# A change to a kernel

A Trainium2 kernel in Tile. Each change is traced through the code before it is run; then its result is given, and at the end why.

## The inputs

From the reference program:

~~~python
D_MODEL = 1024
BATCH = 1
SEQ = 512
DEPTH = 2
HG_HEADS = 4
HG_DIM = 128
HG_WIDTH = HG_HEADS * HG_DIM
HG_CHUNK = 64
NSA_HEADS = 8
NSA_KV_HEADS = 2
NSA_GROUP = NSA_HEADS // NSA_KV_HEADS
NSA_DIM = 64
NSA_WIDTH = NSA_HEADS * NSA_DIM
NSA_KV_WIDTH = NSA_KV_HEADS * NSA_DIM
CMP_LEN = 32
CMP_STRIDE = 16
CMP_HIDDEN = 256
SLC_LEN = 64
SLC_TOP = 16
SLC_QBLOCK = 32
WINDOW = 512
SWA_QBLOCK = 128
N_BRANCH = 3
MIX_WIDTH = HG_WIDTH + NSA_WIDTH
D_FF = ((8 * D_MODEL + 3 * 256 - 1) // (3 * 256)) * 256
ROPE_THETA = 10000.0
RMS_EPS = 1e-6
NEG = -1e30
FORCED_SCORE = 1e9
IN_SPLITS = (HG_WIDTH, HG_WIDTH, HG_WIDTH, HG_WIDTH, NSA_WIDTH,
             NSA_KV_WIDTH, NSA_KV_WIDTH, NSA_KV_WIDTH, NSA_KV_WIDTH, NSA_KV_WIDTH, NSA_KV_WIDTH,
             NSA_HEADS * N_BRANCH)
IN_WIDTH = sum(IN_SPLITS)
IN_SPLIT_POINTS = tuple(int(v) for v in np.cumsum(IN_SPLITS)[:-1])
DEPTH_2 = 1
HEAD_DIM = 64
FOX_HEADS = 8
FOX_WIDTH = FOX_HEADS * HEAD_DIM
DIFF_HEADS = 4
def setup_inputs(seed=0):
    out = dict(first_inputs(seed))
    for name, value in second_inputs(seed + 1).items():
        if name != "x":
            out[name + "_2"] = value
    return out
def setup_inputs(seed=0):
    import zlib
    import numpy as np
    out = dict(_drawn_inputs(seed))
    spreads = {}
    factors = {'hg_lb_logits': 5.621,
     'q_gain': 4.261,
     'k_gain': 4.115,
     'cmp_pe_k': 3.168,
     'g_mix_2': 3.455,
     'b_fgate_2': 4.58,
     'lambda_q2_2': 3.255,
     'lambda_k2_2': 8.0,
     'g_diff_sub_2': 7.875,
     'g_cross_2': 8.0,
     'g_mem_2': 8.0,
     'g_ffn_2': 2.915,
     'b_group_2': 8.0,
     'b_expert_2': 8.0,
     'g_final_2': 2.757}
    for name, (base, spread) in spreads.items():
        noise = np.random.default_rng([zlib.crc32(name.encode()), seed]).standard_normal(out[name].shape)
        drawn = base * np.exp(spread * noise) if base else spread * noise
        out[name] = __import__('jax').numpy.asarray(drawn.astype(out[name].dtype))
    for name, factor in factors.items():
        out[name] = (out[name] * factor).astype(out[name].dtype)
    return out
~~~

## The kernel

This version passes the check below. Parts that the changes do not touch are left out, as marked.

~~~python
import math
import numpy as np
import concourse.bass as bass
import concourse.tile as tile
from concourse import mybir
from concourse._compat import with_exitstack
F32 = mybir.dt.float32
F32R = mybir.dt.float32r
BF = mybir.dt.bfloat16
I32 = mybir.dt.int32
AF = mybir.ActivationFunctionType
OP = mybir.AluOpType
# ... lines 13 to 20 stand in the diff
D = 1024
DEPTH = 2
FF = 2816
NE = 32
CAP = 64
NEG = -1.0e30
_CONST_COLS = {}
_EARLY = ("rot", "blk64", "cmpmask", "vblk", "lmask", "cos", "sin", "sgn", "freq")
def _constants():
    cols, parts, at = _CONST_COLS, [], 0
    def add(name, a):
        nonlocal at
        a = np.asarray(a, np.float32).reshape(128, -1)
        cols[name] = (at, a.shape[1])
        at += a.shape[1]
        parts.append(a)
    p = np.arange(128)
    add("ident", np.eye(128))
# ... lines 39 to 56 left out
    for i, h in enumerate((1, 2, 4, 8, 16, 32)):
        tc_ = np.arange(64)
        t = (tc_ // h) * 2 * h + h + tc_ % h
        same = p[:, None] // (2 * h) == t[None, :] // (2 * h)
# ... lines 61 to 84 left out
    a, at = [], 0
# ... lines 86 to 101 left out
def _col(v):
    return v.reshape(-1, 128).T
def _params(x):
    cols, parts, at = _PAR_COLS, [], 0
# ... lines 106 to 111 left out
    for l in range(DEPTH):
# ... lines 113 to 118 left out
        for w in "kv":
            add(f"pe_{w}{l}", np.tile(x[f"cmp_pe_{w}"][l].T, (2, 1)))
# ... lines 121 to 126 left out
    wr = np.concatenate([x["w_group_2"][0], x["w_expert_2"][0]], 1)
    add("w_route", wr.reshape(8, 128, 36).transpose(1, 0, 2))
# ... lines 129 to 137 left out
def _layout(inp):
    x = {k: np.asarray(v) for k, v in inp.items()}
    o = {}
    o["xT"] = np.ascontiguousarray(x["x"][0].T.reshape(8, 128, T).transpose(1, 0, 2))
    o["memT"] = np.ascontiguousarray(x["mem_2"][0].T.reshape(8, 128, 256).transpose(1, 0, 2))
# ... lines 143 to 151 left out
    o["g_final"] = x["g_final_2"].reshape(1, D)
# ... lines 153 to 155 left out
    for l in range(DEPTH):
# ... lines 157 to 164 left out
        wo.append(np.concatenate([_flat(_chunks(x["w_out"][l][a:a + 512], range(0, D, 128))) for a in (0, 512)]))
        f = x["w_ffn_in"][l]
        fi.append(_chunks(f, [s for j in range(22) for s in (128 * j, FF + 128 * j)]))
        fo.append(_flat(_chunks(x["w_ffn_out"][l], range(0, D, 128))))
# ... lines 169 to 177 left out
    o["bbr"] = np.ascontiguousarray(np.stack([_flat(_chunks(x[n][0], range(0, D, 128))) for n in ("w_branch_a_2", "w_branch_b_2")]))
    o["bwo"] = np.ascontiguousarray(_chunks(x["w_out_2"][0], range(0, D, 128)))
# ... lines 180 to 183 left out
    o["co"] = np.ascontiguousarray(x["w_co_2"][0].reshape(2, 128, D))
    o["coT"] = np.ascontiguousarray(x["w_co_2"][0].T.reshape(8, 128, 256).transpose(1, 0, 2))
# ... lines 186 to 192 left out
class Net:
    def __init__(self, tc, aps):
        self.tc, self.nc, self.a = tc, tc.nc, aps
    def tile(self, shape, dt, name):
        return self.sb.tile(shape, dt, name=name, bufs=CAPS.get(name, 1))
# ... lines 198 to 202 left out
    def gate(self, t, gate):
        self.nc.gpsimd.tensor_copy(t[:CAP, :1], gate[:CAP, :1])
    def tt(self, out, a, b, op, eng=None):
        (eng or self.nc.vector).tensor_tensor(out, a, b, op=op)
    def split(self, hi, lo, src, scale=None):
        nc = self.nc
        if scale is None:
            nc.scalar.activation(hi, src, AF.Copy)
            nc.vector.tensor_tensor(lo, src, hi.bitcast(F32), op=OP.subtract)
        else:
            nc.scalar.activation(hi, src, AF.Copy, scale=scale)
            nc.vector.scalar_tensor_tensor(lo, src, scale, hi.bitcast(F32), op0=OP.mult, op1=OP.subtract)
    def wload(self, ap, width, lane=""):
        nc = self.nc
        if lane:
# ... lines 218 to 221 left out
            wh, wl = [self.tile([128, 1024], F32R, name=n) for n in ("fwh", "fwl")]
        else:
# ... lines 224 to 228 left out
            wh, wl = [x[:, j + i % 2] for j in (0, 2)]
# ... lines 230 to 239 left out
    def tmp(self):
        return self.tile([128, 512], F32, name="tmp")
    def hx(self):
        return self.mmT("lev")
    def mmT(self, name="mm"):
        return self.pp.tile([128, 512], F32, name=name, bufs=PSUM_BUFS[name])
    def c(self, name):
        at, n = _CONST_COLS[name]
        if name in _EARLY:
            at -= self.const.shape[1]
            return self.const2[:, at:at + n]
        return self.const[:, at:at + n]
    def p(self, name):
        at, n = _PAR_COLS[name]
        return self.par[:, at:at + n]
    def eps(self, i):
        at, n = _CONST_COLS["eps"]
        return self.const[:, at + i:at + i + 1]
    def wstream(self, ap, lane=""):
        n = ap.shape[0]
        for i in range(n):
            wh, wl = self.wload(ap[i], 1024, lane)
# ... lines 262 to 269 left out
    def norm(self, src, gain, n=512, pfx="x", spread=True):
# ... lines 271 to 288 left out
        if spread:
            rstd = self.rstd if n == 512 else self.tile([128, n], F32, name=pfx + "rstd")
            pb = self.mmT("X")
# ... lines 292 to 294 left out
    def sums(self, ps, sq, ones, nb, w=1, rows=slice(0, 128)):
        for b in range(nb):
            self.nc.tensor.matmul(ps[:, b * w:b * w + w], sq[rows, b * 128:b * 128 + 128], ones, start=True, stop=True)
    def rows(self, r):
# ... lines 299 to 301 left out
        nc.tensor.transpose(ps[:n, :128], r, self.c("ident"))
        t = self.tile([8, 128], F32, name="rT")[:n]
# ... lines 304 to 308 left out
    def spread_pe(self, ps, r, nb, rows=128, stride=1, at=0):
# ... lines 310 to 312 left out
            nc.vector.tensor_scalar(d[:, b * 128:b * 128 + 128], self.c("ident"), r[:, b * stride:b * stride + 1], None, op0=OP.mult)
        nc.tensor.matmul(ps[at:at + rows, :nb * 128], self.c("ones")[:, :rows], d[:, :nb * 128], start=True, stop=True)
    def spread(self, out, d, nb, at=0, stride=1):
# ... lines 316 to 322 left out
        x = self.tile([128, 8], F32, name="rsx")[:p, :n]
        y = self.tile([128, 8], I32, name="rsy")[:p, :n]
        t = self.tile([128, 8], F32, name="rst")[:p, :n]
        nc.vector.tensor_scalar(x, ms, scale, eps, op0=OP.mult, op1=OP.add)
# ... lines 327 to 334 left out
    def tokens(self, ap, ntile, kper, n, xs, rtok, nb, evac, lane=""):
        pss = [self.mmT("tok") for b in range(nb)]
        for i in range(ntile):
            wh, wl = self.wload(ap[i], kper * n, lane)
# ... lines 339 to 372 left out
        nc.scalar.activation(x, ps, AF.Copy, scale=gain)
# ... lines 374 to 379 left out
        t = self.tile([128, 8], F32, name="hr")
        self.tt(t.rearrange(v, h=2), ms.rearrange(v, h=2), rt, OP.mult)
        self.tt(t.rearrange(v, h=2), t.rearrange(v, h=2), rt, OP.mult)
        self.rsqrt(r, t, scale, eps)
        self.tt(r.rearrange(v, h=2), r.rearrange(v, h=2), rt, OP.mult)
    def nsa_k(self, ps, gain, cos, sin, rtok):
# ... lines 386 to 388 left out
        nc.scalar.activation(x, ps, AF.Copy, scale=gain)
# ... lines 390 to 392 left out
        pb = self.mmT("X")
# ... lines 394 to 396 left out
        return self.k_stack(x, into=self.tile([128, 2, 2, 512], F32R, name="KK"))
# ... lines 398 to 406 left out
        tt = self.tile([128, 2, 512], F32R, name="T")
# ... lines 408 to 421 left out
                kh, kl = [self.tile([128, n], F32R, name=m) for m in ("KH", "KL")]
# ... lines 423 to 430 left out
    def scores(self, tq, kk, qb, n, mask, extra=None):
        nc = self.nc
        S = self.mmT("S")
# ... lines 434 to 441 left out
    def p_tiles(self, widths=(128, 256, 384, 512), name="P"):
        P = self.tile([128, sum(widths)], F32, name=name)
        return [P[:, sum(widths[:i]):sum(widths[:i + 1])] for i in range(len(widths))]
    def softmax_rows(self, Ps, scores, scale=None, gate=None):
        nc = self.nc
        nb = CAPS["sb"]
        for q0 in range(0, 4, nb):
            st = self.tile([128, 4, 4], F32, name="st")[:, :, :nb]
            for i in range(nb):
                n = 128 * (q0 + i + 1)
                S = scores(q0 + i, n)
# ... lines 453 to 457 left out
                nc.scalar.activation(Ps[q0 + i], S[:, :n], AF.Exp, bias=b, scale=1.0 if scale is None else scale[q0 + i],
                                     accum_out=st[:, 1, i:i + 1])
# ... lines 460 to 464 left out
    def softmax(self, P, S, n, scale=None):
        nc = self.nc
        st = self.tile([128, 4], F32, name="st")
# ... lines 468 to 475 left out
    def transposed(self, Ps, causal=True, two=True):
        nc = self.nc
        groups = ((0,), (1,), (2, 3)) if causal else ((0,), (1,))
        res = {}
        for g in groups:
            pt = self.mmT(self.ptn)
            at, where = 0, {}
            for kc in g:
                w = 512 - 128 * kc if causal else 512
                where[kc] = (at, w)
                for qb in range(kc if causal else 0, 4):
                    o = at + (qb - (kc if causal else 0)) * 128
                    nc.tensor.transpose(pt[:, o:o + 128], Ps[qb][:, kc * 128:kc * 128 + 128], self.c("ident"))
                at += w
            if two:
                p = [self.tile([128, 512], F32R, name=m) for m in ("pth", "ptl")]
                self.split(p[0][:, :at], p[1][:, :at], pt[:, :at])
            else:
                p = [self.tile([128, 512], F32, name="pth")]
                self.nev = (self.nev + 1) % 3
                if self.nev < 1:
                    nc.vector.tensor_copy(p[0][:, :at], pt[:, :at])
                else:
                    nc.scalar.activation(p[0][:, :at], pt[:, :at], AF.Copy)
            for kc in g:
                o, w = where[kc]
                res[kc] = ([x[:, o:o + w] for x in p], 512 - w)
        return res
# ... lines 504 to 523 left out
        self.nc.vector.tensor_scalar(P, P, r, None, op0=OP.mult)
    def out_heads(self, O, row0, hi, lo):
        nc = self.nc
        r = slice(row0, row0 + 64)
        if O.shape[0] == 128:
            s, t = self.tmp(), self.tmp()
            nc.scalar.activation(t[:64], O[64:], AF.Copy)
            self.tt(s[:64], O[:64], t[:64], OP.add)
            O = s[:64]
        nc.scalar.activation(hi[r], O, AF.Copy)
        nc.vector.tensor_tensor(lo[r], O, hi[r].bitcast(F32), op=OP.subtract)
    def nsa_cv(self, l, xs, rstd, rtok):
        nc = self.nc
        n = {}
        st = self.wstream(self.a["w1"][l])
        n["stream"], n["k"], n["q"], n["pc"], n["rq"] = st, {}, {}, {}, {}
        cmp_in = []
        for i in range(2):
            ps = self.chunk(st, xs)
            xc = self.tile([128, 512], F32, name="xc")
# ... lines 544 to 554 left out
        nc.scalar.activation(gate, gl, AF.Tanh, scale=0.5)
# ... lines 556 to 568 left out
    def compress(self, l, n):
# ... lines 570 to 572 left out
        for i, s in enumerate("kv"):
            xc = n["cmp_in"][i]
# ... lines 575 to 588 left out
            for t in range(4):
                wh, wl = self.wload(self.a["c1"][l][4 * i + t], 1024)
# ... lines 591 to 599 left out
            pt = self.mmT("X")
            for kk in range(2):
                nc.tensor.transpose(pt[:, kk * 64:kk * 64 + 64], hid[:, kk * 128:kk * 128 + 128], self.c("ident")[:64, :64])
# ... lines 603 to 612 left out
        for kk in range(2):
# ... lines 614 to 626 left out
        nc.vector.tensor_scalar(dg, self.c("ident")[:64, :64], rk, None, op0=OP.mult)
# ... lines 628 to 634 left out
        self.tt(y.rearrange(v, g=2)[:, :, :31], p3[:, :64].rearrange(v, g=2)[:, :, :31], table("sin"), OP.mult)
        xv = x.rearrange(v, g=2)[:, :, :31]
        self.tt(xv, xv, table("cos"), OP.mult)
        self.tt(xv, xv, y.rearrange(v, g=2)[:, :, :31], OP.add)
# ... lines 639 to 653 left out
    def cmp_probs(self, l, n, g):
        nc = self.nc
        kh, kl = n["kc"]
        pt = self.mmT(self.ptn)
        gs = slice(g * 32, g * 32 + 32)
        for qb in range(4):
            S = self.mmT("S")
# ... lines 661 to 666 left out
            P = self.tile([128, 4, 32], F32, name="Pc")
            for h in range(4):
                nc.vector.scalar_tensor_tensor(P[:, h, :], S[:, h * 32:h * 32 + 32], n["rq"][g * 4 + h][qb], m3[:, h, :], op0=OP.mult, op1=OP.add)
            st = self.tile([128, 2, 4], F32, name="stc")
# ... lines 671 to 674 left out
            nc.vector.reciprocal(st[:, 0, :], st[:, 1, :])
# ... lines 676 to 679 left out
            self.tt(P, P, st[:, 0, :, None].to_broadcast([128, 4, 32]), OP.mult)
            nc.tensor.transpose(pt[:, qb * 128:qb * 128 + 128], P.rearrange("p a b -> p (a b)"), self.c("ident"))
        n["pc"][g] = self.tile([128, 512], F32, name="pch")
        nc.scalar.activation(n["pc"][g], pt, AF.Copy)
    def nsa_pair(self, l, n, c, hi, lo):
        nc = self.nc
        g = c // 2
        O = self.mmT("O")
        v = n["v"][0]
        heads, rows = (2 * c, 2 * c + 1), (slice(0, 64), slice(64, 128))
        for h, r in zip(heads, rows):
            nc.tensor.matmul(O[r], n["vc"][g][:, h % 4, :], n["pc"][g], start=True, stop=False)
        steps = (((0, 1), ((0, (0, 1)),)), ((2, 3), ((0, (2, 3)),)), ((), ((1, (2, 3)),)), ((), ((2, (2, 3)),)), ((), ((1, (1,)), (3, (3,)))))
        for br in range(2):
            Ps = [self.p_tiles() for h in heads]
            vs = slice(br * 128 + g * 64, br * 128 + g * 64 + 64)
            for qbs, blocks in steps:
                if qbs:
                    st = self.tile([128, 4, 4], F32, name="st")
                    for i, qb in enumerate(qbs):
                        w = 128 * (qb + 1)
                        for j, h in enumerate(heads):
                            o, scale = slice(2 * j + i, 2 * j + i + 1), n["rq"][h][qb]
                            S = self.scores(n["q"][h], n["k"][br, g], qb, w, True)
                            nc.vector.tensor_reduce(st[:, 0, o], S[:, :w], axis=AX.X, op=OP.max, negate=True)
                            self.tt(st[:, 3, o], st[:, 0, o], scale, OP.mult)
                            nc.scalar.activation(Ps[j][qb], S[:, :w], AF.Exp, bias=st[:, 3, o], scale=scale, accum_out=st[:, 1, o])
                    nc.vector.reciprocal(st[:, 2], st[:, 1])
# ... lines 708 to 710 left out
                    for i, qb in enumerate(qbs):
                        for j in range(2):
                            self.by_row(Ps[j][qb], st[:, 2, 2 * j + i:2 * j + i + 1])
                pt = self.mmT(self.ptn)
                at, where = 0, []
                for kc, qs in blocks:
                    for j in range(2):
                        where.append((kc, j, qs, at))
                        for qb in qs:
                            nc.tensor.transpose(pt[:, at:at + 128], Ps[j][qb][:, kc * 128:kc * 128 + 128], self.c("ident"))
                            at += 128
                p = self.tile([128, 512], F32, name="pth")
                nc.scalar.activation(p, pt, AF.Copy)
                for kc, j, qs, o in where:
                    w = 128 * len(qs)
                    nc.tensor.matmul(O[rows[j], qs[0] * 128:qs[0] * 128 + w], v[:, kc, vs], p[:, o:o + w],
                                     start=False, stop=br == 1 and kc == 3)
        nc.scalar.activation(hi, O, AF.Copy)
        nc.vector.tensor_tensor(lo, O, hi.bitcast(F32), op=OP.subtract)
    def hgrn_proj(self, l, xs, rstd):
        nc = self.nc
        st = self.wstream(self.a["w3"][l])
        f2, kk, qq = [[self.tile([128, 1024], F32, name=n) for i in range(2)] for n in ("lf", "kk", "qq")]
        for c in range(4):
            ps = self.chunk(st, xs)
            f = self.tmp()
            self.tt(f, ps, rstd, OP.mult)
            nc.scalar.activation(f, f, AF.Sigmoid)
            s = slice((c % 2) * 512, (c % 2) * 512 + 512)
            lf = f2[c // 2][:, s]
            nc.vector.tensor_scalar(lf, f, self.lb1[:, l, c:c + 1], self.lb0[:, l, c:c + 1], op0=OP.mult, op1=OP.add)
            nc.vector.tensor_scalar(kk[c // 2][:, s], lf, -1.0, 1.0, op0=OP.mult, op1=OP.add)
        for c in range(4):
            ps = self.chunk(st, xs)
            s = slice((c % 2) * 512, (c % 2) * 512 + 512)
            self.half_silu(qq[c // 2][:, s], ps, rstd)
        return dict(lf=f2, k=kk, q=qq, stream=st, A=[], kf=[])
    def hgrn_values(self, l, r, xs, rtok):
        v = self.tile([128, 4, 512], F32, name="v")
        def evac(b, ps):
            self.nc.scalar.activation(v[:, b, :], ps, AF.Copy, scale=rtok[:, b:b + 1])
        self.tokens(self.a["w4"][l], 4, 2, 512, xs, rtok, 4, evac)
        r["v"] = v
    def hgrn_levels(self, l, r):
        nc = self.nc
        every = slice(0, 128)
        def blocks(A, rows, off, *dims, hd=None):
            a = A[rows, hd or 0, off:off + 1]
            lead = [list(A.ap[1])] if hd is None else []
            return bass.AP(tensor=a.tensor, offset=a.offset, ap=[a.ap[0]] + lead + list(dims))
        idn = self.c("ident")
        idn = bass.AP(tensor=idn.tensor, offset=idn.offset, ap=[idn.ap[0], [0, 2], [0, 2], [1, 128]])
        for i in range(2):
            A = self.tile([128, 2, 1664], F32, name="A")
            r["A"].append(A)
            for half in range(2):
                ps = self.hx()
                for cc in range(2):
                    ch = 2 * half + cc
                    for hd in range(2):
                        s = slice(hd * 512 + ch * 128, hd * 512 + ch * 128 + 128)
                        o = (hd * 2 + cc) * 128
                        nc.tensor.matmul(ps[:, o:o + 128], r["k"][i][:, s], r["q"][i][:, s], start=True, stop=True)
                self.tt(blocks(A, every, 1024 * half, [512, 2], [1, 128]), ps.rearrange("p (a b t) -> p a b t", a=2, b=2), idn, OP.mult)
        for i in range(2):
            for x in (r["lf"][i], r["k"][i]):
# ... lines 777 to 779 left out
        for lev in range(9):
            for i in range(2):
                c, e, q, A = r["lf"][i], r["k"][i], r["q"][i], r["A"][i]
# ... lines 783 to 787 left out
                eu = self.tile([128, 512], F32, name="eu")
                nc.scalar.activation(eu.rearrange(cpt, h=h), cv[:, :, 1, :], AF.Exp)
                if lev == 0:
                    kf = self.tile([128, 1024], F32, name="kf")
                    r["kf"].append(kf)
                    nc.scalar.activation(kf, e, AF.Exp)
                else:
                    kf = r["kf"][i]
                    nc.scalar.activation(kf.rearrange(v, s=2, h=h)[:, :, 0, :], ev[:, :, 0, :], AF.Exp)
# ... lines 797 to 799 left out
                qp = eu
                self.tt(qp.rearrange(cpt, h=h), qv[:, :, 1, :], eu.rearrange(cpt, h=h), OP.mult)
                ps = self.hx()
                if h <= 64:
                    m = 64 if h == 64 else 128
                    for ch in range(4):
                        for hd in range(2):
                            o = (hd * 4 + ch) * 64
                            nc.tensor.matmul(ps[:m, o:o + 64], kf[:, hd * 512 + ch * 128:hd * 512 + ch * 128 + m],
                                             qp[:, hd * 256 + ch * 64:hd * 256 + ch * 64 + 64], start=True, stop=True)
                    if h == 64:
                        nc.vector.tensor_copy(blocks(A, slice(0, 64), 64, [512, 4], [1, 64]), ps[:64].rearrange("p (a b t) -> p a b t", a=2, b=4))
                    else:
                        mk = lm[:, lev, 0:1]
                        mk = bass.AP(tensor=mk.tensor, offset=mk.offset, ap=[mk.ap[0], [0, 4], [h, 64 // h], [1, h]])
                        for hd in range(2):
                            dst = blocks(A, every, h, [512, 4], [2 * h, 64 // h], [1, h], hd=hd)
                            nc.vector.copy_predicated(dst, mk, ps[:, hd * 256:hd * 256 + 256].rearrange("p (b n h) -> p b n h", b=4, h=h))
                elif h == 128:
                    for b in range(2):
                        for hd in range(2):
                            o = (hd * 2 + b) * 128
                            nc.tensor.matmul(ps[:, o:o + 128], kf[:, hd * 512 + b * 256:hd * 512 + b * 256 + 128],
                                             qp[:, hd * 256 + b * 128:hd * 256 + b * 128 + 128], start=True, stop=True)
                    nc.scalar.activation(blocks(A, every, 128, [1024, 2], [1, 128]), ps.rearrange("p (a b t) -> p a b t", a=2, b=2), AF.Copy)
                else:
                    for b in range(2):
                        if b:
                            ps = self.hx()
                        for hd in range(2):
                            nc.tensor.matmul(ps[:, hd * 256:hd * 256 + 256], kf[:, hd * 512 + b * 128:hd * 512 + b * 128 + 128],
                                             qp[:, hd * 256:hd * 256 + 256], start=True, stop=True)
                        a0 = 512 * b + 256 - 128 * b
                        nc.scalar.activation(A[:, :, a0:a0 + 256], ps.rearrange("p (a b) -> p a b", a=2), AF.Copy)
    def hgrn_out(self, l, r, i, xs, rstd, m):
        nc = self.nc
        A = r["A"][i]
        for hd in range(2):
            h = 2 * i + hd
            ps = self.hx()
            for sb in range(4):
                nc.tensor.matmul(ps[:, sb * 128:], r["v"][:, sb, h * 128:h * 128 + 128], A[:, hd, 512 * sb:512 + 384 * sb], start=sb == 0, stop=sb == 3)
            o, sq = self.tmp(), self.tmp()
            nc.scalar.activation(sq, ps, AF.Square)
            nc.scalar.activation(o, ps, AF.Copy, scale=self.p(f"gnorm{l}"))
            p2 = self.hx()
            self.sums(p2, sq, self.c("ones")[:, 0:1], 4)
            r4 = self.tile([128, 4], F32, name="r4")
            self.rsqrt(r4, p2[:, :4], 1.0 / 128, 1e-6)
            pb = self.hx()
            self.spread_pe(pb, r4, 4)
            self.tt(o, o, pb, OP.mult)
            pg = self.chunk(r["stream"], xs)
            z = self.tmp()
            self.half_silu(z, pg, rstd)
            self.tt(o, o, z, OP.mult)
            self.split(*m[h], o)
    def residual(self, w, xs, then=None, lane=""):
        st = self.wstream(w, lane)
        for m in range(8):
            ps = self.chunk(st, xs, out=self.mmT(lane + "mm"))
            self.tt(self.h[:, m, :], self.h[:, m, :], ps, OP.add)
            if then:
                then(m)
    def layer1(self, l):
        nc = self.nc
        xs, rstd, rtok = self.norm(self.h, self.p(f"norm_mix{l}"))
        mt = [self.tile([128, 2, 2, 512], F32R, name=f"m{i}") for i in range(8 // 2)]
        m = [[mt[k // 2][:, k % 2, i] for i in range(2)] for k in range(8)]
        self.fgate, self.ngate = rtok, 0
# ... lines 870 to 877 stand in the diff
            self.cmp_probs(l, v["n"], g)
        def H(h):
# ... lines 880 to 885 stand in the diff
            v["r"] = self.hgrn_proj(l, xs, rstd)
        def L(i):
            self.hgrn_levels(l, v["r"])
        def A(i):
            self.hgrn_values(l, v["r"], xs, rtok)
        def O(i):
            self.hgrn_out(l, v["r"], i, xs, rstd, m)
        def R(i):
            self.residual(self.a["wo"][l][4 * i:4 * i + 4], m[4 * i:4 * i + 4], lane=("f", "")[i])
        F = dict(K=K, Q=Q, C=C, H=H, V=V, W=W, P=P, L=L, A=A, O=O, R=R)
        steps = ORDER.split()
        for step in steps:
            F[step[0]](int(step[1]))
        xs, rstd, rtok = self.norm(self.h, self.p(f"norm_ffn{l}"))
        hid = []
        st = self.wstream(self.a["fi"][l])
        for j in range(22):
            pg = self.chunk(st, xs)
            pu = self.chunk(st, xs)
            g = self.tmp()
            u = self.tmp()
# ... lines 907 to 913 left out
    def rope_tables(self):
# ... lines 915 to 919 left out
        a, k, r = self.tmp(), self.tmp(), self.tmp()
# ... lines 921 to 935 left out
        nc.scalar.activation(self.c("sin")[:, :512], a, AF.Sin, scale=self.c("sgn"))
        nc.scalar.activation(self.c("cos")[:, :512], r, AF.Sin)
    def forget_rows(self, xs, rstd):
        nc = self.nc
        wh = self.tile([128, 64], F32R, name="wfh")
        wl = self.tile([128, 64], F32R, name="wfl")
        self.after(wh, rstd)
        self.after(wl, rstd)
        self.split(wh, wl, self.p("w_flog"))
        ps = self.mmT("X")
        for k in range(8):
            s = slice(8 * k, 8 * k + 8)
            self.mm3(ps[:8], (wh[:, s], wl[:, s]), xs[k], k == 0, k == 7)
        x, e, u, w = [self.tmp()[:8] for _ in range(4)]
# ... lines 950 to 953 left out
        nc.scalar.activation(e, e, AF.Exp)
        nc.vector.tensor_scalar(u, e, 1.0, None, op0=OP.add)
        nc.vector.scalar_tensor_tensor(e, u, 1.0, e, op0=OP.subtract, op1=OP.subtract)
        nc.scalar.activation(u, u, AF.Ln)
        nc.scalar.activation(w, u, AF.Exp, scale=-1.0)
        self.tt(e, e, w, OP.mult)
        nc.vector.tensor_scalar(x, x, 0.0, None, op0=OP.min)
        self.tt(x, x, u, OP.subtract)
        self.tt(x, x, e, OP.add)
        one = self.tmp()[:8]
        nc.vector.tensor_scalar(one, rstd[:8], 0.0, 1.0, op0=OP.mult, op1=OP.add)
        nc.vector.tensor_tensor_scan(u, one, x, 0.0, op0=OP.mult, op1=OP.add)
        cc = self.tile([128, 512], F32R, name="cc")
        nc.vector.tensor_scalar(cc[:64], rstd[:64], 0.0, None, op0=OP.mult)
        nc.scalar.activation(cc[:8], u, AF.Copy, scale=-1.0)
        nc.vector.scalar_tensor_tensor(cc[32:40], u, -1.0, cc[:8].bitcast(F32), op0=OP.mult, op1=OP.subtract)
        return cc
    def fox(self, xs, rstd, rtok, ya):
# ... lines 972 to 976 left out
        for j in range(2):
            sel0 = self.tmp()
            self.after(sel0, rtok)
            nc.sync.dma_start(sel0, ms[:, j * 512:j * 512 + 512])
            nc.scalar.activation(selt.rearrange("p a b -> p (a b)")[:, j * 512:j * 512 + 512], sel0, AF.Copy)
        def evac(b, ps):
            self.values_in(v, b, ps, rtok[:, b:b + 1])
        st = self.wstream(self.a["bfqk"])
        for c in range(4):
# ... lines 986 to 990 left out
            for s in range(2):
                h = 2 * c + s
                O = self.mmT("O")
                Ps = self.p_tiles()
                self.softmax_rows(Ps, lambda qb, w: self.scores(q[s], k[s], qb, w, True, (selt[:40, h, :], cc[:40])))
                pts = self.transposed(Ps)
                for kc in range(4):
                    p, q0 = pts[kc]
                    vk = v[0][:, kc, h]
                    self.pv(O[:, q0:], vk, p, kc == 0, kc == 3)
                self.out_heads(O, s * 64, *ya[c])
    def diff(self, xs, rstd, rtok, yb):
# ... lines 1003 to 1005 left out
        for j in range(2):
# ... lines 1007 to 1009 left out
            nc.vector.tensor_reduce(lam[:, j:j + 1], pr, axis=AX.X, op=OP.add)
        nc.scalar.activation(lam[:, 2:4], lam[:, 0:2], AF.Exp)
        self.tt(lam[:, 4:5], lam[:, 3:4], lam[:, 2:3], OP.subtract)
# ... lines 1013 to 1015 left out
        r8 = self.column(4)
        nc.vector.tensor_scalar(r8, rtok, 0.125, None, op0=OP.mult)
# ... lines 1018 to 1020 left out
        st = self.wstream(self.a["bdqk"])
        for h in range(4):
            x = self.tmp()
            nc.scalar.activation(x, self.chunk(st, xs), AF.Copy)
# ... lines 1025 to 1028 left out
            Ps, P2s = self.p_tiles(), self.p_tiles(name="P2")
            for qb in range(4):
                w = 128 * (qb + 1)
                P1, P2 = Ps[qb], P2s[qb]
                r1 = self.softmax(P1, self.scores(q[0], k[0], qb, w, True), w, r8[:, qb:qb + 1])
                r2 = self.softmax(P2, self.scores(q[1], k[1], qb, w, True), w, r8[:, qb:qb + 1])
                self.tt(r2, r2, lam[:, 5:6], OP.mult)
                self.by_row(P2, r2)
                nc.vector.scalar_tensor_tensor(P1, P1, r1, P2, op0=OP.mult, op1=OP.add)
            pts = self.transposed(Ps, two=False)
            O = self.mmT("O")
            for kc in range(4):
                p, q0 = pts[kc]
                vs = slice(h * 128, h * 128 + 128)
                self.pv(O[:, q0:], v[0][:, kc, vs], p, kc == 0, kc == 3)
            o, sq = self.tmp(), self.tmp()
            nc.scalar.activation(sq, O, AF.Square)
            nc.scalar.activation(o, O, AF.Copy, scale=lam[:, 6:7])
            p2 = self.mmT("X")
            self.sums(p2, sq, self.c("ones")[:, 0:1], 4)
            r4 = self.tile([128, 4], F32, name="r4")
            self.rsqrt(r4, p2[:, :4], 1.0 / 128, 1e-5)
            pb = self.tmp()
            self.spread(pb, self.rows(r4), 4)
            self.tt(o, o, pb, OP.mult)
# ... lines 1054 to 1056 left out
        st = self.wstream(self.a["bga"][i], lane)
# ... lines 1058 to 1063 left out
    def branch(self, i, ys, ts, out, lane=""):
        st = self.wstream(self.a["bbr"][i], lane)
        for m, t in enumerate(ts):
            out(m, t, self.chunk(st, ys, out=self.mmT(lane + "mm")))
    def mix2(self):
        nc = self.nc
        self.ptn = "PU"
# ... lines 1071 to 1078 left out
        self.fgate, self.ngate = rtok, 0
# ... lines 1080 to 1088 left out
        def then(m):
            if m == CAPS["m0"]:
                nc.gpsimd.tensor_copy(self.first, self.h[:, m, :1])
        self.residual(self.a["bwo"], mg, then)
    def memory(self, gate):
# ... lines 1094 to 1102 left out
        wr = self.p("w_route").rearrange("p (k n) -> p k n", k=8)
        pr = self.mmT("X")
        for c in range(2):
            for k in range(8):
                nc.tensor.matmul(pr[:, c * 36:c * 36 + 36], coT[:, k, c * 128:c * 128 + 128], wr[:, k, :], start=k == 0, stop=k == 7)
        self.cr = [self.tile([128, 72], F32R, name=n) for n in ("crh", "crl")]
        self.split(*self.cr, pr[:, :72])
        st = self.wstream(self.a["ck"])
        mem = self.tile([128, 8, 256], F32R, name="mem")
        mv = self.tile([128, 2, 256], F32, name="memv")
        mk = mem[:, :8].rearrange("p (h a) n -> p h a n", h=4)
        self.mk = []
        for c in range(2):
            x = self.scaled(self.chunk(st, ms, n=256)[:, :256], mrstd, n=256)
            self.mk += self.k_stack(x, 256, mk[:, 2 * c:2 * c + 2])
        def evac(b, ps):
            nc.scalar.activation(mv[:, b, :], ps[:, :256], AF.Copy, scale=mtok[:, b:b + 1])
        self.tokens(self.a["cv"], 2, 4, 256, ms, mtok, 2, evac)
        self.mv = mv
    def cross(self):
        nc = self.nc
        v = self.mv
        xs, rstd, rtok = self.norm(self.h, self.p("g_cross"), spread=False)
# ... lines 1126 to 1134 stand in the diff
        r8 = self.column(4)
# ... lines 1136 to 1164 stand in the diff
        nc = self.nc
        self.x_d = self.tc.dram_tile([T, D], F32, name="x_d")
        wr = self.p("w_route").rearrange("p (k n) -> p k n", k=8)
# ... lines 1168 to 1174 stand in the diff
            for i, s in enumerate(halves):
                pt = self.mmT(self.ptn)
                for j in range(4):
                    nc.tensor.transpose(pt[:, j * 128:j * 128 + 128], self.h[:, 4 * i + j, tok[b]], self.c("ident"))
                if i:
# ... lines 1180 to 1189 stand in the diff
        outs = [(b, i) for b in range(4) for i in range(2)]
        for g in (outs[:4], outs[4:]):
            pss = [self.mmT("lev") for _ in g]
            for c, (wh, wl) in enumerate(ws):
                for ps, (b, i) in zip(pss, g):
                    self.mm3(ps, [x[:, tok[b]] for x in o[c]], (wh[:, halves[i]], wl[:, halves[i]]), c == 0, c == 1)
            for ps, (b, i) in zip(pss, g):
                x = xt[b][:, halves[i]]
                self.tt(x, x, ps, OP.add)
                nc.scalar.activation(self.tmp(), x, AF.Square, accum_out=sq[:, 4 * i + b:4 * i + b + 1])
                if i:
                    nc.sync.dma_start(self.x_d[tok[b], :], xt[b])
        for b in range(4):
            for c in range(2):
                n = slice(c * 36, c * 36 + 36)
                self.mm3(new[b], [x[:, tok[b]] for x in o[c]], (ph[:, n], pL[:, n]), c == 0, c == 1)
        self.tt(self.lg, self.lg, pn[:, :144], OP.add)
        self.ms = self.column(4)
        self.tt(self.ms, sq[:, :4], sq[:, 4:], OP.add)
    def moe(self, out):
        nc, tc = self.nc, self.tc
        list_d = tc.dram_tile([T * NE, 3], I32, name="list_d")
        y_d = tc.dram_tile([2 * T, D], F32, name="y_d")
# ... lines 1213 to 1215 left out
        at = {}
# ... lines 1217 to 1236 left out
        sel, pos, tmp, ohs = part(once, 4, 32), part(once, 4, 32), part(once, 8, 32), part(once, 8, 32)
        rank, row, rowm = part(once, 8), part(once, 2, 4), part(once, 2, 4)
# ... lines 1239 to 1247 left out
        self.rsqrt(rt, self.ms, 1.0 / D, 1e-6)
        pl = self.lg
# ... lines 1250 to 1253 left out
        def onehot(oh, v, m, down, n):
            self.tt(oh, v, bc(m, n), OP.is_equal)
            self.tt(oh, oh, self.c(down)[:, None, :].to_broadcast([128, 4, n]), OP.mult)
            nc.vector.tensor_reduce(col(10), oh, axis=AX.X, op=OP.max)
# ... lines 1258 to 1261 left out
        nc.vector.tensor_reduce(col(0), gl, axis=AX.X, op=OP.max)
# ... lines 1263 to 1267 left out
        nc.vector.tensor_reduce(col(2), sel, axis=AX.X, op=OP.max)
        onehot(oh1, sel, col(2), "down32", 32)
        nc.vector.scalar_tensor_tensor(sel.rearrange(fb), oh1.rearrange(fb), -3.0e30, sel.rearrange(fb), op0=OP.mult, op1=OP.add)
        nc.vector.tensor_reduce(col(3), sel, axis=AX.X, op=OP.max)
        onehot(oh2, sel, col(3), "down32", 32)
        self.tt(M, oh1, oh2, OP.add)
        pp = self.mmT("X")
# ... lines 1275 to 1280 left out
        two = [128, 2, 4, 32]
        def pick(v, out):
            self.tt(tmp.rearrange("p (j b) n -> p j b n", j=2), ohs.rearrange("p (j b) n -> p j b n", j=2), v, OP.mult)
            nc.vector.tensor_reduce(out, tmp, axis=AX.X, op=OP.add)
# ... lines 1285 to 1287 left out
        pick(pos[:, None].to_broadcast(two), rank)
        self.tt(hot, self.c("iota64")[:, None, :].to_broadcast([128, 8, 64]), bc(rank, 64), OP.is_equal)
        self.tt(ent[:, :, :32], bc(rowm.rearrange("p a b -> p (a b)"), 32), ohs, OP.mult)
        for i in range(2):
            if i == 1:
                self.tt(ent[:, :, 32:].rearrange("p (j b) n -> p j b n", j=2), ohs.rearrange("p (j b) n -> p j b n", j=2),
                        rt[:, None, :, None].to_broadcast(two), OP.mult)
            pli = self.mmT("X")
            for b in range(8):
                nc.tensor.matmul(pli[:CAP, :32], hot[:, b, :], ent[:, b, 32 * i:32 * i + 32], start=b == 0, stop=b == 7)
            if i == 1:
                nc.vector.tensor_copy(rtp[:CAP], pli[:CAP, :32])
            else:
                nc.vector.tensor_scalar(li[:CAP, 1], pli[:CAP, :32], 2048.0, None, op0=OP.add)
                nc.vector.tensor_scalar(li[:CAP, 0], li[:CAP, 1], 1, None, op0=OP.arith_shift_right)
        nc.vector.tensor_copy(cnt, pc[:, :32])
        self.tt(ge, gl, bc(col(0), 4), OP.subtract, nc.gpsimd)
        nc.scalar.activation(ge, ge, AF.Exp)
        nc.vector.tensor_reduce(col(1), ge, axis=AX.X, op=OP.add)
        self.tt(col(4), col(3), col(2), OP.subtract, nc.gpsimd)
        nc.scalar.activation(col(4), col(4), AF.Exp)
        nc.gpsimd.tensor_scalar(col(5), col(4), 1.0, None, op0=OP.add)
        self.tt(col(5), col(5), col(1), OP.mult, nc.gpsimd)
        nc.vector.reciprocal(col(6), col(5))
        self.tt(col(7), col(6), col(4), OP.mult, nc.gpsimd)
        place, entry = part(keep, 8, dt=I32), part(keep, 2, 4, 3, dt=I32)
        def places():
            exp = part(once, 8)
            nc.gpsimd.tensor_copy(exp[:CAP, :1], last[0][:, :1])
            pick(self.c("iota32")[:, None, None, :].to_broadcast(two), exp)
# ... lines 1318 to 1321 left out
        def full_list():
            big = self.tmp()[:, :T * NE * 3 // 128].bitcast(I32)
            nc.gpsimd.memset(big, 1 << 20)
            nc.gpsimd.dma_start(list_d.rearrange("(p a) o -> p (a o)", p=128), big)
            for b in range(4):
                for j in range(2):
                    nc.gpsimd.indirect_dma_start(
                        out=list_d[:, :], out_offset=bass.IndirectOffsetOnAxis(ap=place[:, 4 * j + b:4 * j + b + 1], axis=0),
# ... lines 1330 to 1332 left out
        nc.vector.tensor_copy(ready[:CAP], li[:CAP, 0, :1])
        ring, nring = [], CAPS["ring"]
# ... lines 1335 to 1351 left out
        def gather(xg, li_e):
            nc.gpsimd.indirect_dma_start(
                out=xg, out_offset=None, in_=self.x_d[:, :],
                in_offset=bass.IndirectOffsetOnAxis(ap=li_e[0], axis=0), bounds_check=T - 1, oob_is_err=False)
        one, two_ = slice(0, CAP), slice(CAP, 2 * CAP)
        def front(xg, li_e, wgu, pool="mm"):
            nc.scalar.activation(xg[:CAP], xg[:CAP], AF.Copy, scale=li_e[2])
            pt = self.mmT(self.ptn)
            for k in range(8):
                nc.tensor.transpose(pt[:, k * 64:k * 64 + 64], xg[:CAP, k * 128:k * 128 + 128], self.c("ident")[:CAP, :CAP])
            x = self.tile([128, 8, CAP], F32, name="ex")
            self.tt(x, pt.rearrange("p (k n) -> p k n", k=8), self.p("g_ffn")[:, :, None].to_broadcast([128, 8, CAP]), OP.mult)
            ps = self.mmT(pool)
            for t in range(4):
                w = weights(wgu[t])
                for kk in range(2):
                    k = 2 * t + kk
                    for i, r in enumerate((one, two_)):
                        at = 1024 * i + 512 * kk
# ... lines 1371 to 1373 left out
            h = self.tile([CAP, 512], F32, name="eh")
            self.tt(h, ps[two_], sg[two_], OP.mult)
            return h
        def back(h, li_e, wd):
            f3 = "p a b -> p (a b)"
            pt = self.mmT(self.ptn)
            for k in range(4):
                nc.tensor.transpose(pt[:, k * 64:k * 64 + 64], h[:, k * 128:k * 128 + 128], self.c("ident")[:CAP, :CAP])
            hT = self.tile([128, 4, CAP], F32, name="ehT")
            nc.vector.tensor_copy(hT.rearrange(f3), pt[:, :256])
# ... lines 1384 to 1419 left out
            nc.gpsimd.tensor_scalar(dg[:, i * 128:i * 128 + 128], self.c("ident"), s4[:, i // 2, 6 + i % 2:7 + i % 2], None, op0=OP.mult)
        idn = self.tile([128, 128], F32, name="idn")
        self.gate(idn, y)
        nc.gpsimd.tensor_copy(idn, self.c("ident"))
# ... lines 1424 to 1428 left out
        nc.vector.tensor_reduce(cmax, cnt, axis=AX.X, op=OP.max)
# ... lines 1430 to 1446 left out
        nl = CAPS["nl"]
        lo, hi = slice(0, nl), slice(nl, D)
# ... lines 1449 to 1470 left out
def tile_net(ctx, tc, aps, out):
    nc = tc.nc
    N = Net(tc, aps)
    N.ptn = "PT"
    N.sb = ctx.enter_context(tc.tile_pool(name="sb"))
    N.pp = ctx.enter_context(tc.tile_pool(name="pp", space=PSUM))
# ... lines 1477 to 1501 left out
    nc.gpsimd.tensor_copy(N.identb, N.c("ident"))
    mk = N.tile([128, 128], F32, name="mk")
# ... lines 1504 to 1506 left out
    wr = N.p("w_route").rearrange("p (k n) -> p k n", k=8)
# ... lines 1508 to 1510 left out
    lg = N.p("lb").rearrange("p (l c) -> p l c", l=2)
# ... lines 1512 to 1545 left out
~~~

## The check

Each version is built for the chip and then run in the instruction-level simulator with its race detector on. The run must end, and the outputs must be finite and agree with the reference within bounds. A version can fail by a data race, a semaphore race, a deadlock, NaN or inf, wrong values, a read of memory that it has not written, or a refusal by the build. The simulator fills memory that was never written with NaN and refuses most reads of bytes that still belong to an earlier tile. Tile gives a tile its slot at its first write; tiles of one tag take their slots in the order in which the code first writes them, while other ready work may be reordered; a deadlock over slots is found when the kernel is built. The race detector takes semaphore waits and drains, with what follows from them, as order. Queue order serves between TensorE's matmuls and transposes, except in the row-tile case below; on another engine it does not order a compute instruction's write after an earlier compute instruction's read, whatever the distance. It also counts as data races, when nothing orders them, two engines on one PSUM bank and 32-partition quadrant, reads included; two matmuls from different row tiles of one tiling mode into one bank and quadrant; and two Pool instructions in which different Q7 cores both read or both write the same 16 partitions, the cores being counted from each operand's start partition. A wait on an engine's compute instruction covers its earlier compute instructions. Most reads of SBUF or PSUM bytes last written under another tensor's name are refused, padding included.

## Change 1, to the kernel above

~~~diff
--- before.py
+++ after.py
@@ -13,8 +13,8 @@
 AX = mybir.AxisListType
 PSUM = bass.MemoryType.PSUM
 PSUM_BUFS = dict(mm=3, fmm=2, tok=4, lev=4, S=3, PT=2, PU=2, O=1, X=2)
-CAPS = dict(rT=2, m0=6, sb=1, nl=512, g0=4, w=3, wh=2, wl=2, tmp=5, lf=2, kk=2, KK=2, qq=2, A=2, eu=3, kf=2, xc=1, rq=4, KH=4, KL=4, T=4, Pc=2,
-            P=4, P2=2, pth=2, ptl=3, st=8, stc=2, r4=2, rsx=3, rsy=3, rst=3, hr=2, xtok=2, mh=8, ml=8,
+CAPS = dict(rT=2, m0=6, sb=1, nl=512, g0=5, w=3, wh=2, wl=2, tmp=5, lf=2, kk=2, KK=2, qq=2, A=2, eu=3, kf=2, xc=2, rq=4, KH=4, KL=4, T=4, Pc=2,
+            P=4, P2=2, pth=3, ptl=3, st=8, stc=2, r4=2, rsx=3, rsy=3, rst=3, hr=2, xtok=2, mh=8, ml=8,
             hh=22, hl=22, gt=10, sq=2, fw=1, fwh=2, fwl=2, yh=8, yl=8, mgh=8, mgl=8, MKH=4, MKL=4, yt=4, xt=4, ring=20, xgs=2, esg=2, eh=2, ex=2, ehT=2, ey=2, fs=4, fo=4)
 ORDER = "P0 L0 A0 V0 O0 O1 W0 K0 Q0 Q1 C0 H0 H1 K1 Q2 Q3 C1 H2 H3 R0 R1"
 T = 512
@@ -870,8 +870,6 @@
         v = dict()
         def K(g):
             self.nsa_k_chunk(l, v["n"], xs, rtok, g)
-            if not g:
-                self.fgate = v["n"]["k"][0, 0][0].bitcast(F32)
         def Q(c):
             self.nsa_q_chunk(l, v["n"], xs, rtok, c)
         def C(g):
@@ -880,6 +878,7 @@
             self.nsa_pair(l, v["n"], h, *m[4 + h])
         def V(i):
             v["n"] = self.nsa_cv(l, xs, rstd, rtok)
+            self.fgate = v["n"]["v"][0][:, 3]
         def W(i):
             self.compress(l, v["n"])
         def P(i):
@@ -1126,9 +1125,7 @@
         self.early = rtok
         self.xgs = []
         for i in range(CAPS["xgs"]):
-            if i == 0:
-                both = self.tile([128, 2, D], F32, name="xg")
-            t = both[:CAP, i]
+            t = self.tile([CAP, D], F32, name=f"xg{i}")
             nc.gpsimd.tensor_copy(t.rearrange("p (a b) -> p a b", a=2), self.h[:CAP, 6:8, :])
             self.xgs.append(t)
         st = self.wstream(self.a["cq"])
@@ -1136,29 +1133,44 @@
         nc.vector.tensor_scalar(r8, rtok, 0.125, None, op0=OP.mult)
         o = [[self.tile([128, 512], F32R, name=n) for n in ("yh", "yl")] for k in range(2)]
         qs = [q for c in range(2) for q in self.q_stack(self.chunk(st, xs))]
-        for h in range(4):
-            O = self.mmT("O")[:64]
-            P = self.tile([128, 4, 256], F32, name="P2")
+        rows = (slice(0, 64), slice(64, 128))
+        for c in range(2):
+            O = self.mmT("O")
+            P = [self.tile([128, 4, 256], F32, name="P2") for a in range(2)]
             for j in range(2):
-                S = self.mmT("S")
-                for i in range(2):
-                    q = qs[h][:, (2 * j + i) * 128:(2 * j + i) * 128 + 128]
-                    nc.tensor.matmul(S[:, i * 256:i * 256 + 256], q, self.mk[h][0][:, :256], start=True, stop=False)
-                    nc.tensor.matmul(S[:, i * 256:i * 256 + 256], q, self.mk[h][1][:, :256], start=False, stop=True)
-                m = self.tile([128, 2, 4], F32, name="st")
-                nc.vector.tensor_reduce(m[:, :, 0], S.rearrange("p (a b) -> p a b", a=2), axis=AX.X, op=OP.max, negate=True)
-                self.tt(m[:, :, 1], m[:, :, 0], r8[:, 2 * j:2 * j + 2], OP.mult)
-                for i in range(2):
-                    nc.scalar.activation(P[:, 2 * j + i, :], S[:, i * 256:i * 256 + 256], AF.Exp, bias=m[:, i, 1:2],
-                                         scale=r8[:, 2 * j + i:2 * j + i + 1], accum_out=m[:, i, 2:3])
-                nc.vector.reciprocal(m[:, :, 3], m[:, :, 2])
-                for i in range(2):
-                    nc.vector.tensor_scalar(P[:, 2 * j + i, :], P[:, 2 * j + i, :], m[:, i, 3:4], None, op0=OP.mult)
-            pts = self.transposed([P[:, i, :] for i in range(4)], causal=False, two=False)
-            for kc in range(2):
-                vs = slice(h * 64, h * 64 + 64)
-                nc.tensor.matmul(O, v[:, kc, vs], pts[kc][0][0], start=kc == 0, stop=kc == 1)
-            self.out_heads(O, (h % 2) * 64, *o[h // 2])
+                for a in range(2):
+                    h = 2 * c + a
+                    S = self.mmT("S")
+                    for i in range(2):
+                        q = qs[h][:, (2 * j + i) * 128:(2 * j + i) * 128 + 128]
+                        nc.tensor.matmul(S[:, i * 256:i * 256 + 256], q, self.mk[h][0][:, :256], start=True, stop=False)
+                        nc.tensor.matmul(S[:, i * 256:i * 256 + 256], q, self.mk[h][1][:, :256], start=False, stop=True)
+                    m = self.tile([128, 2, 4], F32, name="st")
+                    nc.vector.tensor_reduce(m[:, :, 0], S.rearrange("p (a b) -> p a b", a=2), axis=AX.X, op=OP.max, negate=True)
+                    self.tt(m[:, :, 1], m[:, :, 0], r8[:, 2 * j:2 * j + 2], OP.mult)
+                    for i in range(2):
+                        nc.scalar.activation(P[a][:, 2 * j + i, :], S[:, i * 256:i * 256 + 256], AF.Exp, bias=m[:, i, 1:2],
+                                             scale=r8[:, 2 * j + i:2 * j + i + 1], accum_out=m[:, i, 2:3])
+                    nc.vector.reciprocal(m[:, :, 3], m[:, :, 2])
+                    for i in range(2):
+                        nc.vector.tensor_scalar(P[a][:, 2 * j + i, :], P[a][:, 2 * j + i, :], m[:, i, 3:4], None, op0=OP.mult)
+                for kc in range(2):
+                    pt = self.mmT(self.ptn)
+                    for a in range(2):
+                        for i in range(2):
+                            at = a * 256 + i * 128
+                            nc.tensor.transpose(pt[:, at:at + 128], P[a][:, 2 * j + i, kc * 128:kc * 128 + 128], self.c("ident"))
+                    p = self.tile([128, 512], F32, name="pth")
+                    if kc:
+                        nc.vector.tensor_copy(p, pt)
+                    else:
+                        nc.scalar.activation(p, pt, AF.Copy)
+                    for a in range(2):
+                        vs = slice((2 * c + a) * 64, (2 * c + a) * 64 + 64)
+                        nc.tensor.matmul(O[rows[a], j * 256:j * 256 + 256], v[:, kc, vs], p[:, a * 256:a * 256 + 256], start=kc == 0, stop=kc == 1)
+            hi, lo = o[c]
+            nc.scalar.activation(hi, O, AF.Copy)
+            nc.vector.tensor_tensor(lo, O, hi.bitcast(F32), op=OP.subtract)
         self.late = o[1][0].bitcast(F32)
         self.by_tokens(o)
     def by_tokens(self, o):
@@ -1168,7 +1180,7 @@
         xt = [self.tile([128, D], F32, name="xt") for b in range(4)]
         halves = [slice(0, 512), slice(512, D)]
         po, pn = self.mmT("tok"), self.mmT("tok")
-        old, new = [[p[:, b * 36:b * 36 + 36] for b in range(4)] for p in (po, pn)]
+        new = [pn[:, b * 36:b * 36 + 36] for b in range(4)]
         self.lg = self.tile([128, 144], F32, name="logits")
         tok = [slice(b * 128, b * 128 + 128) for b in range(4)]
         for b in range(4):
@@ -1180,10 +1192,20 @@
                     nc.vector.tensor_copy(xt[b][:, s], pt)
                 else:
                     nc.scalar.activation(xt[b][:, s], pt, AF.Copy)
+        side = (slice(0, 36), slice(64, 100))
+        for k in range(8):
+            nc.tensor.matmul(po[side[k % 2]], wr[:, k, :], self.h[:, k, :], start=k < 2, stop=k >= 6)
+        lt = self.tmp()
+        nc.gpsimd.memset(lt, 0.0)
+        pt = self.mmT(self.ptn)
+        for r in side:
+            nc.scalar.activation(lt[r], po[r], AF.Copy)
         for b in range(4):
-            for k in range(8):
-                nc.tensor.matmul(old[b], self.h[:, k, tok[b]], wr[:, k, :], start=k == 0, stop=k == 7)
-        nc.vector.tensor_copy(self.lg, po[:, :144])
+            nc.tensor.transpose(pt[:, tok[b]], lt[:, tok[b]], self.c("ident"))
+        pb = pt.rearrange("p (b n) -> p b n", b=4)
+        lg = self.lg.rearrange("p (b n) -> p b n", b=4)
+        nc.vector.tensor_copy(lg, pb[:, :, side[0]])
+        self.tt(lg, lg, pb[:, :, side[1]], OP.add)
         ws = [self.wload(self.a["co"][c], 1024) for c in range(2)]
         sq = self.column(8)
         ph, pL = self.cr
~~~

### Trace

1. Hunks in order.
- CAPS: `g0` 4→5, `xc` 1→2, `pth` 2→3; SBUF tags `xc`, `pth`.
- `K`: drops the `self.fgate` assignment from `v["n"]["k"][0, 0][0]`.
- `V`: adds `self.fgate = v["n"]["v"][0][:, 3]`.
- `cross`, staging: one [128, 2, 1024] tile `xg` becomes two [64, 1024] tiles `xg0`, `xg1`.
- `cross`, attention: heads run in pairs; PSUM tags `O` (1), `S` (3), `self.ptn` (2); SBUF tags `P2` (2), `st`, `pth`, `yh`, `yl`.
- `by_tokens`: `old` removed.
- `by_tokens`: logits formed transposed in `po` rows 0:36 and 64:100, copied to `lt` (tag `tmp`), transposed into `pt`, summed into `self.lg`.

2. CAPS. `xc` grows by one slot of 512 × 4 = 2048 B per partition, `pth` by the same. The total cannot be formed from the printed lines. The use of `g0` is left out. In `nsa_cv` the loop `for i in range(2)` allocates `xc` twice; two slots let both live at once, which loosens the slot order.

3. `fgate`. ORDER runs `V0` fourth, so the assignment follows `nsa_cv`, and `v["n"]["v"]` is the entry that `nsa_pair` reads as `v[:, kc, vs]` with kc up to 3; index 3 lies inside it. The lines that consume `fgate` (the lane branch of `wload`) are left out. In `layer1` the printed user of lane "f" is `R0`, after `H3`. Can a gate read from `R0` hold the value tile in a cycle? The value tile's other readers are `H0`..`H3`, and `residual` writes none of it. No cycle follows from what is printed.

4. `xg0`, `xg1`. Each takes 1024 × 4 = 4096 B per partition, 8192 B together, equal to the old 2 × 1024 × 4. Each is written whole by `nc.gpsimd.tensor_copy(t.rearrange(...), self.h[:CAP, 6:8, :])`, [64, 2, 512] on both sides, starting at partition 0, so core k reads and writes partitions 16k..16k+15 in both copies. No two cores meet on one group.

5. `P2` slots. `P` holds two tiles at once with `P2=2`. For c=0, j=0, a=0 first writes `P[0]`, a=1 first writes `P[1]`: two slots taken. For c=1 the first Exp into the new `P[0]` needs a release of a c=0 tile, whose last readers are the j=1, kc=1 transposes. Those depend on nothing from c=1. The transposes at trip j read `P[a][:, 2j+i, kc*128:+128]`, written at the same j over all 256 columns. Every byte read has its writer.

6. `S`, `pt`, `pth`. Each `S` takes two groups in sequence: columns 0:256 (start, then accumulate), then 256:512. The second start clears bits only, and the first group is already finished. `pt` receives four transposes at 0, 128, 256, 384, filling 512 columns before the copy. One engine copies each `pt`: ScalarE for kc=0, VectorE for kc=1. `p` columns 0:256 hold head a=0, query blocks 2j and 2j+1; columns 256:512 hold a=1. That matches `p[:, a*256:a*256+256]` into `O[..., j*256:j*256+256]`.

7. Accumulation in `O`. Two groups are open at once in one bank: do their starts interfere? The Trainium skill, "PSUM — Partial Sum Buffer", states that a first matmul clears the written-bits of the whole bank only on the 32-partition quadrants it writes, and that groups in different quadrants are independent. Run j=0: kc=0, a=0 starts rows 0:64 (quadrants 0, 1), columns 0:256; kc=0, a=1 starts rows 64:128 (quadrants 2, 3); kc=1 adds to each with its bits set. Run j=1: kc=0, a=0 clears quadrants 0, 1, writes columns 256:512, and leaves the finished data in 0:256; a=1 does likewise; kc=1 adds. All four matmuls per j contract over 128 partitions from partition 0, so they are column tiles of one row tile and queue order serves. After j=1 all 128 × 512 values are written.

8. Evacuation of `O`. `nc.scalar.activation(hi, O, AF.Copy)` then `nc.vector.tensor_tensor(lo, O, hi.bitcast(F32), ...)`: two engines read one bank, but the second reads `hi` and so follows the first. It has one PSUM tensor input. Head 2c lands in rows 0:64 and head 2c+1 in 64:128 of `o[c]`, as `out_heads(O, (h % 2) * 64, *o[h // 2])` placed them. With `O=1`, the c=1 tile takes the slot after the subtract; nothing in that subtract depends on c=1.

9. Logit matmuls. `wr[:, k, :]` is [128, 36] stationary, `self.h[:, k, :]` is [128, 512] moving, output [36, 512] fp32, one bank wide. k=0 starts rows 0:36 (quadrants 0, 1); k=1 starts rows 64:100 (quadrants 2, 3). k=2, 4, 6 add to the first, k=3, 5, 7 to the second; `stop=k >= 6` ends each. Output start partitions 0 and 64 are among the 0/32/64/96 that the Trainium skill, "TensorE: Matmul & The Clock Gate", allows. The zero regions are disjoint, and even plus odd k covers all eight chunks.

10. `lt`. `nc.gpsimd.memset(lt, 0.0)` writes all 128 × 512 values in SBUF, legal for GpSimd. ScalarE then copies `po[0:36]` and `po[64:100]`, exactly the rows the matmuls wrote, onto the same rows of `lt`; Tile orders those writes after the memset. Unwritten rows 36:64 and 100:128 of `po` are never read. The transposes read `lt[:, tok[b]]` over 128 partitions, where the gaps hold zeros from the memset rather than another tile's bytes.

11. Sum into `self.lg`. After transpose b, `pt[t, b*128 + n]` equals `lt[n, b*128 + t]`. `pb[:, :, 0:36]` is the even-k part for token block b, `pb[:, :, 64:100]` the odd-k part; `lg` is [128, 4, 36] with column b*36 + n, the layout `old[b]` had. The copy writes all 144 columns, and the add reads `lg` from SBUF and one PSUM input, both from partition 0. The Trainium skill, "VectorE: DVE Perf Modes", warns that a same-engine read after write needs a semaphore; Tile derives that wait from the shared `lg`. The later `self.tt(self.lg, self.lg, pn[:, :144], OP.add)` meets matching columns.

12. PSUM slots in `by_tokens`. `po` and `pn` use two of four `tok` slots; `po` is released after the two ScalarE copies. The new `pt` is the ninth of its tag, first written after the eight earlier ones, each freed by its own copy into `xt`.

13. Weighing. No printed line yields a race, a cycle, an unwritten read or a wrong index. What remains open is the SBUF growth of about 4 KiB and the unseen uses of `g0` and `fgate`. The riskiest new access is the transpose of `lt` across partitions the copies do not fill, closed by `nc.gpsimd.memset(lt, 0.0)`; next come the interleaved groups in `O` and `po`, closed by `rows` and `side` falling in separate quadrants. The version is expected to pass.

Verdict before the run: it passes the check (chance of passing: 80 in 100).

### Result

The version passed the check.

## Why change 1 passed

A near version failed with a data race:

~~~text
PsumBankConflict: PSUM bank conflict (core 0): PE WRITE(PU_15090) and the earlier PE WRITE(PU_15090) both use PSUM bank 7, partitions 0-31, and nothing orders them: the earlier instruction is PE instruction #8922 and engine PE is only synchronized with PE instructions through #8902. PSUM collision: two Tensor Engine matmuls from different row tiles (stationary operands at SBUF partitions 0 and 64, tiling mode 64x128) write the same PSUM bank quadrant (partitions 0-127 and 0-127) without ordering. The PE array runs different row tiles of one tiling mode concurrently; on trn2 this is NRT error 1004 (PSUM_COLLISION) at 4 or more fp32 columns per matmul and silently wrong sums at 1-2 columns.
[cut]
~~~

From that version to this one:

~~~diff
--- before.py
+++ after.py
@@ -1197,13 +1197,14 @@
             nc.tensor.matmul(po[side[k % 2]], wr[:, k, :], self.h[:, k, :], start=k < 2, stop=k >= 6)
         lt = self.tmp()
+        nc.gpsimd.memset(lt, 0.0)
         pt = self.mmT(self.ptn)
         for r in side:
             nc.scalar.activation(lt[r], po[r], AF.Copy)
-        for i, r in enumerate(side):
-            for b in range(4):
-                at = i * 144 + b * 36
-                nc.tensor.transpose(pt[:, at:at + 36], lt[r, tok[b]], self.c("ident")[r, r])
-        nc.vector.tensor_copy(self.lg, pt[:, :144])
-        self.tt(self.lg, self.lg, pt[:, 144:288], OP.add)
+        for b in range(4):
+            nc.tensor.transpose(pt[:, tok[b]], lt[:, tok[b]], self.c("ident"))
+        pb = pt.rearrange("p (b n) -> p b n", b=4)
+        lg = self.lg.rearrange("p (b n) -> p b n", b=4)
+        nc.vector.tensor_copy(lg, pb[:, :, side[0]])
+        self.tt(lg, lg, pb[:, :, side[1]], OP.add)
         ws = [self.wload(self.a["co"][c], 1024) for c in range(2)]
         sq = self.column(8)
~~~

The weakest place is the transposing of `lt` into one `pt` bank in `by_tokens`. The deciding rule is in the message and in the Trainium skill, "PSUM — Partial Sum Buffer", and the two agree: TensorE writes from different row tiles of one tiling mode into one bank and quadrant collide, even at disjoint columns, and queue order does not separate them.

The near version ran `nc.tensor.transpose(pt[:, at:at + 36], lt[r, tok[b]], self.c("ident")[r, r])` with `r` starting at partition 0 and at partition 64. Both sets write all 128 partitions of one bank, at columns 0:144 and 144:288. That fits the message: "partitions 0 and 64, tiling mode 64x128", tile `PU_15090`, bank 7. The pair is likely one transpose from each `side`; the message names no source line.

This version issues `nc.tensor.transpose(pt[:, tok[b]], lt[:, tok[b]], self.c("ident"))`. All four transposes take 128 partitions from partition 0, so they share one row tile and queue order serves. The wider read covers rows 36:64 and 100:128, which `nc.gpsimd.memset(lt, 0.0)` writes first; the version without that memset alone was not run.

The `po[side[k % 2]]` matmuls stand in both versions. They are safe because `wr[:, k, :]` and `self.h[:, k, :]` start at partition 0 and the outputs lie in separate quadrants. The simulator pass settles nothing about the chip.

The trace in hindsight. Steps 10 and 13 found the right place but credit `nc.gpsimd.memset(lt, 0.0)` against unwritten reads and never test these transposes for row tiles, the hazard the near version met. Step 10's "over 128 partitions" is the fact that closes it. Step 7 applied the row-tile test to `O` only; step 9 skipped it for `po`.

Steps 2 and 3 rested on left-out lines: the SBUF total, the use of `g0`, the consumers of `fgate`, and the claim about the value tile's other readers. The result settles, for the build and the simulator, that the extra 4096 B per partition fits and that no slot cycle arises.

To carry over. When a change adds matmuls or transposes that write one PSUM tile, check the SBUF start partition and row count of their operands: different row tiles of one tiling mode into one bank and quadrant collide even at disjoint columns, when nothing orders them. Where a matmul's operand is widened to 128 partitions instead, check that every added row is written first.
